# A change to a kernel

A Trainium2 kernel in raw Bass. Each change is traced through the code before it is run; then its result is given, and at the end why.

## The inputs

From the reference program:

~~~python
D_MODEL = 1024
BATCH = 1
SEQ = 256
DEPTH = 2
HEAD_DIM = 64
ATTN_Q_HEADS = 8
ATTN_KV_HEADS = 2
ATTN_GROUP = ATTN_Q_HEADS // ATTN_KV_HEADS
ATTN_WIDTH = ATTN_Q_HEADS * HEAD_DIM
ATTN_KV_WIDTH = ATTN_KV_HEADS * HEAD_DIM
WINDOW = 128
ATTN_BLOCK = 128
RWKV_HEADS = 8
RWKV_WIDTH = RWKV_HEADS * HEAD_DIM
DECAY_LORA = 64
ICLR_LORA = 64
GATE_LORA = 128
RWKV_SIZES = (RWKV_WIDTH, RWKV_WIDTH, RWKV_WIDTH, DECAY_LORA, ICLR_LORA, GATE_LORA)
RWKV_COLS = sum(RWKV_SIZES)
RWKV_LN_EPS = 64e-5
RET_HEADS = 8
RET_WIDTH = RET_HEADS * HEAD_DIM
RET_CHUNK = 128
ROPE_BASE = 10000.0
N_BRANCH = 3
IN_SIZES = (ATTN_WIDTH, ATTN_KV_WIDTH, ATTN_KV_WIDTH, RWKV_COLS,
            RET_WIDTH, RET_WIDTH, RET_WIDTH, RET_WIDTH, N_BRANCH * D_MODEL)
IN_WIDTH = sum(IN_SIZES)
D_FF = -((-8 * D_MODEL) // (3 * 256)) * 256
NORM_EPS = 1e-6
DEPTH_2 = 1
MIX_WIDTH = D_MODEL
MLSTM_WIDTH = MIX_WIDTH // 2
MLSTM_HEADS = 4
MLSTM_HEAD_DIM = MLSTM_WIDTH // MLSTM_HEADS
MLSTM_CHUNK = 128
def setup_inputs(seed=0):
    out = dict(first_inputs(seed))
    for name, value in second_inputs(seed + 1).items():
        if name != "x":
            out[name + "_2"] = value
    return out
def setup_inputs(seed=0):
    import zlib
    import numpy as np
    out = dict(_drawn_inputs(seed))
    spreads = {}
    factors = {'attn_q_norm_g': 8.0,
     'attn_k_norm_g': 8.0,
     'attn_sinks': 29.424,
     'rwkv_w2': 8.0,
     'rwkv_k_k': 7.343,
     'rwkv_k_a': 4.51,
     'rwkv_lnx_g': 4.644,
     'rwkv_lnx_b': 4.991,
     'b_ada_2': 2.696,
     'g_mix_2': 5.49,
     'conv_qk_b_2': 34.292,
     'mlstm_norm_g_2': 8.0,
     'conv_hy_b_2': 3.012,
     'hy_freq_2': 5.851,
     'hyena_norm_g_2': 8.0,
     'g_ffn_2': 5.645,
     'g_final_2': 8.007}
    for name, (base, spread) in spreads.items():
        noise = np.random.default_rng([zlib.crc32(name.encode()), seed]).standard_normal(out[name].shape)
        drawn = base * np.exp(spread * noise) if base else spread * noise
        out[name] = jnp.asarray(drawn.astype(out[name].dtype))
    for name, factor in factors.items():
        out[name] = (out[name] * factor).astype(out[name].dtype)
    return out
~~~

## The kernel

This version passes the check below. Parts that the changes do not touch are left out, as marked.

~~~python
import math
from contextlib import ExitStack
import numpy as np
import concourse.bass as bass
import concourse.mybir as mybir
from concourse.alu_op_type import AluOpType as ALU
F32 = mybir.dt.float32
U32 = mybir.dt.uint32
F32R = mybir.dt.float32r
ACT = mybir.ActivationFunctionType
AX = mybir.AxisListType.X
P = 128
T = 256
TT = T // P
D = 1024
KD = D // P
LAYERS = 2
HD = 64
# ... lines 19 to 31 left out
RW_BLOCKS = 14
H2, DH2 = 4, 128
EXPERTS, CAP, F_E = 16, 32, 2048
IN2 = 3600
# ... lines 36 to 42 stand in the diff
Q_ADA = [30, 31, 32, 33, 34, 37]
Q_COLS = 39
Q_MIX = [[35, 36, 38, 40], [41, 42, 43, 44], [45, 46, 47, 48]]
Q_OUT = N_PROJ + N_ADA + 1 + N_MIX
# ... lines 47 to 49 left out
S_ADA, S_MIX, S_OUT, S_FFN, S_DOWN = [15, 16, 17, 18, 19, 20], [21, 22, 23], 24, 26, 37
# ... lines 51 to 66 left out
BASE_LEVEL, LEVELS = 5, 7
BLOCK = 1 << BASE_LEVEL
# ... lines 69 to 74 left out
def part_count(l, n, half=1):
    before = sum(2 if m in TILED else 1 for m in SPLIT if m < n)
    return FIRST_PARTS - 1 + PARTS * l + before + (half + 1 if n in TILED else 1)
def low_count(l, n, half=1):
# ... lines 79 to 89 left out
PL_N = PL_SINK + 16
D_CS, D_CI, D_MASK, D_Z, D_SEL, D_IOTA, D_TOK, D_NT = 0, 1024, 2048, 3072, 3328, 3840, 4096, 4098
D_WORK, D_N = 3840, 4100
# ... lines 93 to 100 left out
def layer_constants():
# ... lines 102 to 106 left out
    half = HD // 2
# ... lines 108 to 166 left out
def pack_second(a):
    rows = lambda v: np.concatenate([v, np.zeros((P - v.shape[0],) + v.shape[1:], v.dtype)], axis=0)
    b = a["b_in_2"][0]
    bias = np.concatenate([b[:2048], b[2064:]])
# ... lines 171 to 176 left out
def build(nc, io):
    ctx = ExitStack()
    with ctx:
        place = {}
        def sb(name, shape):
            t = ctx.enter_context(nc.sbuf_tensor(name, shape, F32))
            place[name] = nc.sbuf_base - 4 * math.prod(shape[1:])
            return t
        def rounded(name, within, column, shape):
            return nc.alloc_sbuf_tensor_at(name, [P] + shape, F32R, offset=place[within] + 4 * column)
        def sem(name):
            return ctx.enter_context(nc.semaphore(name))
        ring = sb("ring", [P, RING, SLOT])
# ... lines 190 to 202 stand in the diff
        mod = sb("mod", [P, 48])
        bias = sb("bias", [P, 4])
        PS = ctx.enter_context(nc.psum_tensor("PS", [P, 8, 512], F32))
# ... lines 206 to 217 left out
        def banks(at, n, *dims):
            v = PS[:, at:at + n, :].rearrange("p a b -> p (a b)")
            if dims:
                m = 1
                for d in dims:
                    m *= d
                v = v[:, 0:m]
            if len(dims) == 2:
                v = v.rearrange("p (a b) -> p a b", b=dims[1])
            if len(dims) == 3:
                v = v.rearrange("p (a b c) -> p a b c", b=dims[1], c=dims[2])
            return v
# ... lines 230 to 237 left out
        XB = proj[:, B_LORA:B_LORA + 2, :].rearrange("p a b -> p (a b)").rearrange("p (i c) -> p i c", c=BLOCK // 2)
# ... lines 239 to 276 left out
        def high(n):
# ... lines 278 to 281 left out
            tile, first = (high_a, 0) if n < S_OUT else (high_f, S_FFN)
# ... lines 283 to 289 left out
        block_done = sem("block_done")
        const_loaded, par_loaded = sem("const_loaded"), sem("par_loaded")
        x_loaded, lora_loaded, con_loaded = sem("x_loaded"), sem("lora_loaded"), sem("con_loaded")
        bias_set, slot_freed = sem("bias_set"), sem("slot_freed")
# ... lines 294 to 322 left out
        def hrow(h):
            return slice(HD * (h % 2), HD * (h % 2) + HD)
        def matrix(t, h):
# ... lines 326 to 333 stand in the diff
        MASK2 = c2[:, D_MASK:D_MASK + 1024]
        FILT, KF = w_(0, TT, 4, 512), w_(4096, TT, 2, 2, 512)
        HYW3, DELTA = w_(8192, 2048), w_(10240, 2048)
# ... lines 337 to 346 left out
        VT2 = proj[:, 48:52, :].rearrange("p a b -> p (a b)").rearrange("p (a b) -> p a b", b=512)
        G4 = proj[:, 52:56, :]
        AA, NM, EMR, ZER = (proj[:, b:b + 2, :] for b in (0, 2, 4, 6))
# ... lines 350 to 380 stand in the diff
                return ring[:, at, :]
            return tri[:, 0:SLOT] if at == RING else more_slots[:, at - RING - 1, :]
        def place_full(m):
            return place_sems[PLACES[turn(m) % RING_E]]
# ... lines 385 to 398 stand in the diff
         sq2, ss2, std2, h2_ready, act2, dve2, conv_ready, conv_act, gate_rows, ln_rows, rows_ready, em_rows,
         m_tr, m_out, m_s, m_em, m_emo, m_arg, m_exp, m_w, m_num, m_h,
# ... lines 401 to 407 stand in the diff
        PLACE_BASE = [FULL2 + 32 * 5, FULL2 + 32 * 3, FULL2 + 32 * 4] + [0] * (RING_E - RING)
        def out_place(n):
            return (2, 2, 0, 0)[n]
# ... lines 411 to 414 left out
        def second_sync(sp, load, by_rows):
            for n in range(TWO_SLOTS):
                if n < RING:
                    sp.wait_ge(block_done, BASE2 - (RING - 1 - n))
                elif n < 8:
                    sp.wait_ge(block_done, BASE2 + 2 * (n - RING + 1))
                else:
                    sp.wait_ge(block_done, BASE2 + 12 + 2 * ((n - 8) // 2))
# ... lines 423 to 426 left out
                else:
                    s, half = out_place(n - 8), n % 2
                    by_rows(io["w_out_2"][0][:, 256 * (n - 8):256 * (n - 7)], s, 256, ring[:, s, 2048 * half:2048 * (half + 1)])
            def expert_load(e, n, m):
                if n < 8:
                    w = io[("w_gate_2", "w_up_2")[n // 4]][0][e]
                    rows = 2
                    w = w[rows * P * (n % 4):rows * P * (n % 4 + 1), :]
                else:
                    rows = 4
                    w = io["w_down_2"][0][e][rows * P * (n - 8):rows * P * (n - 7), :]
                sp.dma_start(expert_slot(m), w.rearrange("(p r) n -> p (r n)", r=rows)).then_inc(place_full(m), 16)
            def expert_half(e, dh, m):
                for d in (2, 3):
# ... lines 441 to 469 stand in the diff
                    sp.sem_inc(slot_freed, 1)
                    expert_load(PAIR * pair + m // EXPERT_SLOTS, m % EXPERT_SLOTS, m)
            for m in range(PAIR * EXPERT_SLOTS):
                sp.wait_ge(expert_slots, EXPERT_SLOTS * (EXPERTS - PAIR) + EXPERT_SLOTS + m - RING_E + 1)
                sp.sem_inc(slot_freed, 1)
                e, n = EXPERTS - PAIR + m // EXPERT_SLOTS, m % EXPERT_SLOTS
# ... lines 476 to 480 left out
            for n, last in enumerate(OUT_ENDS):
                k = slice(OUT_ENDS[n - 1] + 1 if n else 0, last + 1)
                sp.wait_ge(h2_ready, 2 * KD + 1 + n)
                sp.dma_start(y[:, k, :], hT[:, k, :]).then_inc(out_done, 16)
            sp.wait_ge(out_done, 16 * len(OUT_ENDS))
        def second_pool(pool):
            pool.wait_ge(layer_go, LAYERS)
        def second_tensor(pe):
            nt = nc.tensor
            def token_sums(bank, x, lo=0, hi=2, last=2):
                for t in range(TT):
                    for k in range(lo, hi):
                        mm = nt.matmul(PS[:, bank + t, 0:1], x[:, k, P * t:P * (t + 1)], ones[:, 0:1], start=(k == 0), stop=(k == last - 1))
                return mm
            def token_rows(bank):
                for t in range(TT):
                    mm = nt.transpose(PS[:, bank, T + P * t:T + P * (t + 1)], N_STAT[:, t:t + 1].broadcast_to([P, P]), ident)
                mm.then_inc(ss2, 1)
# ... lines 499 to 523 left out
            def project(lo, hi, scaled=None):
                for q in range(lo, hi):
                    n, half = q // 2, q % 2
# ... lines 527 to 610 left out
            def hyena():
                for o in range(2):
# ... lines 613 to 647 left out
                    for half in range(2):
                        back(half, 2, 4)
                        back(half + 2, 2, 4).then_inc(yt_ready, 1)
# ... lines 651 to 660 left out
            def out():
# ... lines 662 to 668 left out
                for k in range(4, KD):
                    pe.wait_ge(cat_ready, k - 2)
                    out_part(16, 0, k, k + 1)
                out_part(16, 1, 0, KD).then_inc(block_done, 1)
                out_part(17, 0, 4, KD)
                out_part(17, 1, 0, KD).then_inc(block_done, 1)
# ... lines 675 to 677 left out
            YB = [6, 7, 0, 1]
            def zero_banks(chosen):
                for b in chosen:
                    for t in range(TT):
                        mm = nt.matmul(PS[:, b, T * t:T * (t + 1)], ZERO, con[:, 0:T], start=True, stop=False, skip_group_check=True)
                return mm
            def route():
                for k in range(KD):
                    pe.wait_ge(h2_ready, KD + k + 1)
                    for t in range(TT):
# ... lines 688 to 694 stand in the diff
                        for b in range(4):
                            mm = nt.transpose(PS[:, 4 + i, P * b:P * (b + 1)], TOKENS[:, 4 * g + b, P * t:P * (t + 1)], ident)
                        mm.then_inc(tok2, 1)
                turned_tokens(0, 2)
                pe.wait_ge(rt_prob, 1)
                for t in range(TT):
# ... lines 701 to 709 stand in the diff
                for a in range(2):
# ... lines 711 to 727 stand in the diff
                for kk in range(2):
                    k = 2 * (n % 4) + kk
                    for j in range(4):
                        mm = nt.matmul(PS[32 * j:32 * j + 32, 2 + n // 4, :], x(k),
                                       w[:, F_E * kk + 512 * j:F_E * kk + 512 * (j + 1)], start=(k == 0), stop=(k == KD - 1))
                mm.then_inc(expert_slots, 1)
            def turned(e):
                pe.wait_ge(he_ready, e + 1)
                for c in range(4):
                    mm = nt.transpose(PS[:, 4, P * c:P * (c + 1)], HE[:, c::4], ident)
                mm.then_inc(ht_ready, 1)
                pe.wait_ge(ht_out, e + 1)
            def down_products(d, w):
                for dh in range(2):
                    for c in range(4):
                        mm = nt.matmul(PS[32 * c:32 * c + 32, 5 - dh, :], HTE[:, P * c + 32 * d:P * c + 32 * (d + 1)],
                                       w(D * c + 512 * dh), start=(d == 0), stop=(d == 3))
                mm.then_inc(expert_slots, 1)
# ... lines 746 to 754 stand in the diff
                for d in range(2, 4):
                    for c in range(4):
                        at = 512 * (4 * (d - 2) + c)
                        mm = nt.matmul(PS[32 * c:32 * c + 32, 5 - dh, :], HTE[:, P * c + 32 * d:P * c + 32 * (d + 1)],
                                       w[:, at:at + 512], start=False, stop=(d == 3))
                mm.then_inc(expert_slots, 1)
            def scatter(lo, hi):
                for b in range(lo, hi):
                    src = (YE, YE2)[b // 4]
# ... lines 764 to 802 stand in the diff
                down_half(pair, EXPERT_SLOTS + 10, 0)
                pe.wait_ge(ye_ready, 2 * e + 1)
                scatter(0, 2)
                pe.wait_ge(sq2, 4)
                token_sums(2, SQ2, 0, 2, KD)
                down_half(pair, EXPERT_SLOTS + 11, 1)
                scatter(2, 4)
                pe.wait_ge(ye_last, 1)
# ... lines 811 to 815 left out
                mm.then_inc(ss2, 1)
# ... lines 817 to 827 left out
            token_sums(2, SQ1[:, 0:8:7, :]).then_inc(ss2, 1)
# ... lines 829 to 834 left out
            pe.sem_inc(expert_slots, EXPERT_SLOTS)
            route()
            experts()
        def second_scalar(act):
            na = nc.scalar
            def root(n):
                act.wait_ge(ss2, (1, 3, 4)[n - 1])
                at = (2, 6, 2)[n - 1]
                na.activation(N_STAT, PS[:, at:at + TT, 0], ACT.Sqrt, bias=epsc, scale=1.0 / D).then_inc(std2, 1)
            def shifted():
                for k in range(KD):
                    act.wait_ge(h2_scaled, k + 1)
                    na.activation(hT[:, k, :], hT[:, k, :], ACT.Identity, bias=mod[:, k:k + 1]).then_inc(h2_ready, 1)
            def four_roots(n):
                act.wait_ge(r_ss, n)
                na.activation(G_STAT, PS[:, 2, 0:4 * TT], ACT.Sqrt, bias=epsc, scale=1.0 / P).then_inc(r_std, 1)
            def filter_loads():
                act.dma_start(HYW3[0:64, :], io["hy_w3_2"][0]).then_inc(two_loaded, 16)
                act.dma_start(DELTA, io["hy_deltas_2"].partition_broadcast(P).rearrange("p o n -> p (o n)")).then_inc(two_loaded, 16)
            def proj_out(lo, hi):
                for q in range(lo, hi):
                    act.wait_ge(block_done, BASE2 + q + 1)
                    at = IN2_BLOCKS[q // 2]
                    for b in range(2):
                        if at is None:
                            n = 2 * (q % 2) + b
                            ins = na.activation(G4[0:H2, n, :], PS[0:H2, q % 2, T * b:T * (b + 1)], ACT.Identity,
                                                bias=p2[0:H2, P2_BG + n:P2_BG + n + 1])
                        else:
                            n = at + 2 * (q % 2) + b
                            ins = na.activation(proj[:, n, :], PS[:, q % 2, T * b:T * (b + 1)], ACT.Sigmoid if at == 12 else ACT.Identity,
                                                bias=p2[:, P2_BIN + n:P2_BIN + n + 1])
                    ins.then_inc(act2, 1)
            def filter_windows(lo, hi):
                for i in range(lo, hi):
# ... lines 870 to 872 left out
                    na.activation(WIN[:, i % 2, :], DELTA[:, 512 * c:512 * (c + 1)], ACT.Exp, scale=c3[:, D_NT - D_WORK + t:D_NT - D_WORK + t + 1]).then_inc(f_win, 1)
            def filter_spectra(lo, hi):
                for i in range(lo, hi):
                    o, s, kt = i // 4, i // 2 % 2, i % 2
                    act.wait_ge(kf_ready, i + 1)
                    na.activation(KF[:, kt, o, s, :], PS[:, 4 + i % 4, :], ACT.Copy).then_inc(kf_out, 1)
            act.dma_start(c2, io["constants_2"][:, 0:D_WORK]).then_inc(two_loaded, 16)
# ... lines 880 to 892 left out
            na.activation(LF[0:H2], LF[0:H2], ACT.Exp, scale=-1.0).then_inc(ln_rows, 1)
            act.wait_ge(ln_rows, 1)
            na.activation(LF[0:H2], LF[0:H2], ACT.Ln, bias=onec[0:H2, :]).then_inc(ln_rows, 1)
# ... lines 896 to 901 left out
            for t in range(TT):
                na.activation(VT2[:, t, :], PS[:, 4 + t, :], ACT.Copy).then_inc(m_out, 1)
            act.wait_ge(rows_ready, 2)
            na.activation(EMR[0:H2], EMR[0:H2], ACT.Exp, scale=-1.0).then_inc(em_rows, 1)
            proj_out(8, 9)
            act.wait_ge(m_tr, 2)
            na.activation(small[:, 0:16], PS[:, 5, 0:16], ACT.Copy).then_inc(m_out, 1)
            for h in range(H2):
                act.wait_ge(m_em, h + 1)
                na.activation(EMS.rearrange("p a b -> p (a b)"), PS[:, 4, :], ACT.Copy).then_inc(m_emo, 1)
# ... lines 912 to 914 left out
            for o in range(2):
                for t in range(TT):
                    act.wait_ge(z_tr, 2 * o + t + 1)
                    na.activation(ZTOK[:, t, :], PS[:, 6 + t if o else (7, 0)[t], :], ACT.Copy).then_inc(z_out, 1)
                if o == 0:
                    act.wait_ge(m_h, H2)
                    na.activation(E2F, HS2, ACT.Square).then_inc(r_sq, 1)
# ... lines 922 to 928 stand in the diff
            root(2)
            na.activation(bias[:, 3:4], onec, ACT.Exp)
            act.wait_ge(rt_max, 1)
            na.activation(LOG, LOG, ACT.Exp).then_inc(rt_exp, 1)
# ... lines 933 to 944 stand in the diff
                act.wait_ge(ht_ready, e + 1)
                na.activation(HTE, PS[:, 4, :], ACT.Copy).then_inc(ht_out, 1)
            na.activation(bias[:, 3:4], onec, ACT.Sqrt)
            for n in range(4):
                x = slice(2 * n, 2 * n + 2)
                act.wait_ge(moe_sum, n + 1)
                na.activation(SQ2[:, x, :], xT[:, x, :], ACT.Square).then_inc(sq2, 1)
                if n == 0:
                    act.wait_ge(expert_slots, EXPERT_SLOTS * (EXPERTS + 1))
                    na.activation(YE2, PS[:, 4, :], ACT.Copy).then_inc(ye_last, 1)
            root(3)
        def second_vector(dve):
            nv = nc.vector
            count = [0]
            def link(ins):
                count[0] += 1
# ... lines 961 to 970 stand in the diff
                        ins.then_inc(sq2, 1)
            def token_roots(n):
                dve.wait_ge(std2, n)
                return nv.reciprocal(N_STAT, N_STAT)
# ... lines 975 to 1070 left out
            def group_norm(n, x, gain, at, gate):
                dve.wait_ge(r_wide, n)
                wide = banks((4, 6)[n - 1], 2, 4, T)
                for b in range(4):
                    ins = nv.scalar_tensor_tensor(hT[:, at + b, :], x[:, b, :], p2[:, gain + b:gain + b + 1], wide[:, b, :], ALU.mult, ALU.mult)
                    if gate is None:
                        ins.then_inc(cat_ready, 1)
                if gate is not None:
                    link(ins)
                    nv.tensor_tensor(hT[:, at:at + 4, :], hT[:, at:at + 4, :], gate, ALU.mult).then_inc(cat_ready, 1)
            def hyena():
                z = HX2[:, 8:12, :]
                dve.wait_ge(m_h, H2)
                for o in range(2):
                    for kt in range(TT):
                        dve.wait_ge(u2_ready, TT * o + kt + 1)
# ... lines 1087 to 1095 left out
                    for half in range(2):
                        dve.wait_ge(yt_ready, 2 * o + half + 1)
# ... lines 1098 to 1102 left out
                        nv.tensor_tensor(zh, zh, HX2[:, 4 * o + half:4 * o + 4:2, :], ALU.mult).then_inc(z_ready2, 1)
                        dve.wait_ge(z_ready2, 2 * o + half + 1)
# ... lines 1105 to 1112 left out
                group_norm(2, z, P2_HN, 4, None)
            def residual(n, signal, gate, bank):
                for b in range(2):
                    k = 2 * n + b
# ... lines 1117 to 1128 stand in the diff
                link(token_roots(2))
                dve.wait_ge(rt_logit, 1)
                for t in range(TT):
                    ins = nv.scalar_tensor_tensor(LOG[:, t, :], PS[:, 2 + t, 0:EXPERTS], N_STAT[:, t:t + 1], LOG_SHIFT, ALU.mult, ALU.add)
                link(ins)
                link(nv.tensor_reduce(m, LOG, AX, ALU.max))
                nv.tensor_tensor(LOG, LOG, wide(m), ALU.subtract).then_inc(rt_max, 1)
                nv.memset(ZERO, 0.0)
                dve.wait_ge(rt_exp, 1)
# ... lines 1138 to 1144 stand in the diff
                for g in range(groups):
                    v, ix = VAL[:, 8 * g:8 * g + 8], IDXU[:, 8 * g:8 * g + 8].bitcast(U32)
                    link(nv.max(v, AFF))
                    ins = nv.max_index(ix, v, AFF)
# ... lines 1149 to 1151 left out
                    if g == groups - 2:
                        ins.then_inc(topk_done, 1)
                        dve.wait_ge(topk_done, 1)
# ... lines 1155 to 1157 left out
                eye = ident[0:EXPERTS, 0:EXPERTS].unsqueeze(2).broadcast_to([EXPERTS, EXPERTS, CAP])
                nv.tensor_tensor(DIAG[0:EXPERTS, :].rearrange("p (e s) -> p e s", s=CAP), eye,
                                 IDXF.unsqueeze(1).broadcast_to([EXPERTS, EXPERTS, CAP]), ALU.mult).then_inc(diag_ready, 1)
# ... lines 1161 to 1171 stand in the diff
                        dve.wait_ge(moe_sum, k // 2 + 1)
                    ins = nv.tensor_scalar(hT[:, k, :], xT[:, k, :], p2[:, P2_GFIN + k:P2_GFIN + k + 1], None, ALU.mult)
# ... lines 1174 to 1183 stand in the diff
                    nv.tensor_scalar(GE, iota, IG[:, 0, at], IG[:, 1, at], ALU.is_equal, ALU.mult).then_inc(ge_ready, 1)
# ... lines 1185 to 1203 stand in the diff
                for n, b in enumerate((6, 7, 0, 1)):
                    dve.wait_ge(scattered, EXPERTS + n + 1)
                    residual(n, moe_sum, 40, b)
# ... lines 1207 to 1209 left out
            nv.tensor_tensor(SQ1[:, 7, :], xT[:, 7, :], xT[:, 7, :], ALU.mult).then_inc(sq2, 1)
# ... lines 1211 to 1214 left out
            dve.wait_ge(ss2, 2)
            for k in range(KD):
                nv.scalar_tensor_tensor(hT[:, k, :], xT[:, k, :], gs1[:, k:k + 1], PS[:, 2, T:2 * T], ALU.mult, ALU.mult).then_inc(h2_scaled, 1)
            filters()
            mlstm()
            hyena()
            for n in range(4):
# ... lines 1222 to 1228 stand in the diff
            dve.wait_ge(ss2, 5)
            for n, last in enumerate(OUT_ENDS):
                k = slice(OUT_ENDS[n - 1] + 1 if n else 0, last + 1)
                wide = PS[:, 4, T:2 * T].unsqueeze(1).broadcast_to([P, k.stop - k.start, T])
                nv.tensor_tensor(hT[:, k, :], hT[:, k, :], wide, ALU.mult).then_inc(h2_ready, 1)
        block = ctx.enter_context(nc.Block())
        @block.sync
        def _(sp):
            def load(slot, pieces):
                for dst, src in pieces:
                    sp.dma_start(dst, src).then_inc(ring_full[slot], 16)
            def by_rows(w, slot, cols, place=None):
                place = ring[:, slot, :] if place is None else place
# ... lines 1242 to 1246 left out
            for l in range(LAYERS):
                for n in range(LAYER_SLOTS):
                    if n >= RING:
                        sp.wait_ge(block_done, START + LAYER_BLOCKS * l + SLOT_DONE[n - RING])
                    else:
                        sp.wait_ge(block_done, START + LAYER_BLOCKS * l - (RING - 1 - n))
                    sp.sem_inc(slot_freed, 1)
# ... lines 1254 to 1256 left out
                    elif l + n == 0:
                        v = io["w_in"][0][:, IN_ORDER[0]:IN_ORDER[0] + 512].rearrange("(k p) n -> p k n", p=P)
                        r = ring[:, 0, :].rearrange("p (k n) -> p k n", n=512)
                        sp.dma_start(r[:, :, 0:256], v[:, :, 0:256]).then_inc(two_loaded, 16)
                        load(s, [(r[:, k:k + 4, 256:512], v[:, k:k + 4, 256:512]) for k in (0, 4)])
                    elif n < N_PROJ // 2:
                        by_rows(io["w_in"][l][:, IN_ORDER[n]:IN_ORDER[n] + 512], s, 512)
                        if (l, n) == (0, 1):
                            sp.dma_start(con[:, C_BD:], io["constants"][:, C_BD:]).then_inc(con_loaded, 16)
# ... lines 1266 to 1306 left out
        def _(pe):
# ... lines 1308 to 1407 left out
            def tile_part(l, q, b):
                n = q // 2
                out, w = PS[:, bank(l, q), T * b:T * (b + 1)], ring_low[:, n % RING, :]
                h, first = tile_high(q, b), tile_columns(q, b)
# ... lines 1412 to 1537 left out
            def rwkv_levels(l):
# ... lines 1539 to 1541 left out
                for lev in range(BASE_LEVEL, LEVELS):
                    last = lev == LEVELS - 1
# ... lines 1544 to 1787 left out
        def _(act):
# ... lines 1789 to 1829 left out
            def lora_outputs():
                for n, (dst, col) in enumerate(((X1, PL_W0), (AT, PL_A0))):
                    act.wait_ge(lora_done, n + 1)
                    for b in range(HB):
                        na.activation(dst[:, b, :], PS[:, 2 + 2 * n + b // 2, T * (b % 2):T * (b % 2 + 1)], ACT.Sigmoid,
                                      bias=par[:, col + b:col + b + 1]).then_inc(lora_out, 1)
# ... lines 1836 to 2004 left out
        def _(dve):
            nv = nc.vector
            count = [0]
            def link(ins):
                count[0] += 1
                ins.then_inc(vec_order, 1)
                dve.wait_ge(vec_order, count[0])
# ... lines 2012 to 2139 left out
            def solve(lo, hi):
                for j in range(lo, hi):
                    n, m = j // 2 + 1, BLOCK - 1 - j
                    t = solve_tmp[:, 0:m * n].rearrange("p (i c) -> p i c", c=n)
                    rest = XB[:, j + 1:BLOCK, 0:n]
# ... lines 2145 to 2339 left out
            def residual(l, q0, n, blocks, next_slots, m, gain):
                for i in range(n):
# ... lines 2342 to 2352 left out
                    elif i in (1, 3, 5):
                        pair = slice(i - 1, i + 1)
# ... lines 2355 to 2450 left out
def kernel(**inputs):
# ... lines 2452 to 2458 left out
    cond = np.zeros((P, KD, 64), a["c_2"].dtype)
# ... lines 2460 to 2469 left out
    io = {}
    for n, v in arrays.items():
        v = arrays[n] = np.ascontiguousarray(v)
        io[n] = nc.dram_tensor(f"in_{n}", v.shape, mybir.dt.from_np(v.dtype), kind="ExternalInput").ap()
    io["yT"] = nc.dram_tensor("out_yT", (D, T), F32, kind="ExternalOutput").ap()
# ... lines 2475 to 2477 left out
~~~

## The check

Each version is built for the chip and then run in the instruction-level simulator with its race detector on. The run must end, and the outputs must be finite and agree with the reference within bounds. A version can fail by a data race, a semaphore race, a deadlock, NaN or inf, wrong values, a read of memory that it has not written, or a refusal by the build. The simulator fills memory that was never written with NaN and refuses most reads of bytes that still belong to an earlier tile. The race detector takes semaphore waits and drains, with what follows from them, as order. Queue order serves between TensorE's matmuls and transposes, except in the row-tile case below; on another engine it does not order a compute instruction's write after an earlier compute instruction's read, whatever the distance. It also counts as data races, when nothing orders them, two engines on one PSUM bank and 32-partition quadrant, reads included; two matmuls from different row tiles of one tiling mode into one bank and quadrant; and two Pool instructions in which different Q7 cores both read or both write the same 16 partitions, the cores being counted from each operand's start partition. A wait on an engine's compute instruction covers its earlier compute instructions. Most reads of SBUF or PSUM bytes last written under another tensor's name are refused, padding included.

## Change 1, to the kernel above

~~~diff
--- before.py
+++ after.py
@@ -36,7 +36,7 @@
 RING, SLOT = 3, 4096
 PLACES = [3, 1, 5, 6, 7, 4, 2, 0]
 RING_E = len(PLACES)
-PAIR, EXTRA = 2, 8
+PAIR, EXTRA, EXTRAS = 2, 8, 4
 LAYER_SLOTS, TWO_SLOTS, EXPERT_SLOTS = 45, 12, 12
 START, TWO_BLOCKS = RING, 20
 N_PROJ, N_ADA, N_MIX, N_OUT, N_FFN, N_DOWN = 30, 6, 12, 4, 22, 8
@@ -190,13 +190,14 @@
         xT = sb("xT", [P, KD, T])
         hT = sb("hT", [P, KD, T])
         con = sb("con", [P, C_N])
+        proj = sb("proj", [P, 60, T])
+        lora = sb("lora", [P, 1024])
+        solve_tmp = sb("solve_tmp", [P, 144])
         par = sb("par", [P, PL_N])
-        lora = sb("lora", [P, 1024])
-        proj = sb("proj", [P, 60, T])
+        spare = sb("spare", [P, 5 * T - 1024 - 144 - PL_N])
         work = sb("work", [P, 16640])
         small = sb("small", [P, 64])
         tri = sb("tri", [P, 2 * TT * HEADS * P])
-        solve_tmp = sb("solve_tmp", [P, 144])
         stat = sb("stat", [P, 68])
         KK_STAT, ATT_STAT, LN_STAT, OC_STAT = stat[:, 0:16], stat[:, 16:36], stat[:, 36:52], stat[:, 52:68]
         cond = sb("cond", [P, KD, 64])
@@ -326,8 +327,8 @@
             return HEADS * t + HEADS // 2 * (h % 2) + h // 2
         c2 = w_(12288, D_WORK)
         c3 = cond.rearrange("p k n -> p (k n)")[:, 0:D_N - D_WORK]
+        wrt = cond.rearrange("p k n -> p (k n)")[:, 264:264 + KD * EXPERTS].rearrange("p (k e) -> p k e", e=EXPERTS)
         p2 = w_(16384, P2_N)
-        wrt = lora[:, 256:384].rearrange("p (k e) -> p k e", e=EXPERTS)
         hyw1, hyw2 = lora[0:33, 384:448], lora[0:64, 448:512]
         ARG, TRN = lora[0:64, 512:768], lora[0:64, 768:1024]
         CS, CI = (c2[:, c:c + 1024].rearrange("p (a s n) -> p a s n", s=2, n=T) for c in (D_CS, D_CI))
@@ -350,31 +351,35 @@
         ACOL = small[:, 0:16].rearrange("p (d t h) -> p d t h", t=TT, h=H2)
         gs1, gs2 = small[:, 16:24], small[:, 24:32]
         QK2, HX2 = proj[:, 28:36, :], proj[:, 36:48, :]
-        tok_high, tok_low = rounded("tok_high", "proj", 0, [TT, D]), rounded("tok_low", "proj", 49 * T, [TT, D])
-        XS = proj[:, 8:24, :].rearrange("p e (k s) -> p e k s", s=CAP)
-        XSE = proj[:, 24, :].rearrange("p (k s) -> p k s", s=CAP)
-        PICK = rounded("pick", "proj", 25 * T, [TT, 512])
-        GE = proj[:, 29, :]
         flat = lambda a: proj[:, a:a + 2, :].rearrange("p a b -> p (a b)")
-        HSE, HE, HTE, YE = flat(32), flat(34), flat(36), flat(38)
-        AFF = proj[0:EXPERTS, 40, :]
+        TOK = proj[:, 0:8, :].rearrange("p a b -> p (a b)").rearrange("p (t d) -> p t d", d=D)
+        PICK = cond.rearrange("p k n -> p (k n)")[:, 264:264 + TT * PAIR * CAP].rearrange("p (t s) -> p t s", s=PAIR * CAP)
+        GE = proj[:, 24, :]
+        ROW = flat(25)
+        XS = flat(27).rearrange("p (k s) -> p k s", s=PAIR * CAP)
+        HSE, HTE = flat(29), flat(31)
+        HE, YE, YE2 = HSE, HSE, HTE
+        ZERO = proj[:, 31, 0:P]
+        TOKENS = proj[:, 33:41, :]
+        AFF = proj[0:EXPERTS, 41, :]
         DIAG = flat(42)
         LOG = proj[:, 44, 0:32].rearrange("p (t e) -> p t e", e=EXPERTS)
         VAL, IDXU, IDXF = proj[0:EXPERTS, 45, 0:32], proj[0:EXPERTS, 45, 32:64], proj[0:EXPERTS, 45, 64:96]
         REP = proj[0:EXPERTS, 46, :].rearrange("p (a r s) -> p a r s", r=4, s=CAP)
-        IG = proj[:, 47, 0:32].rearrange("p (a e) -> p a e", e=EXPERTS)
-        ST4 = proj[:, 47, 32:64]
-        ZERO = proj[:, 48, 0:P]
-        SQ2, STD2, RSTD2 = proj[:, 48:56, :], proj[:, 40, :], proj[:, 41, :]
+        IG = small[:, 32:64].rearrange("p (a e) -> p a e", e=EXPERTS)
+        ST4 = stat[:, 40:40 + 2 * TT]
+        SQ_ROUTE, SQ2 = proj[:, 24:28, :], proj[:, 0:8, :]
         E2F = w_(0, 4, T)
         G_STAT = stat[:, 0:4 * TT]
         more_slots = w_(0, 4, SLOT)
-        YE2 = flat(30)
-        SQ1, TOKENS = proj[:, 50:58, :], proj[:, 16:24, :]
+        SQ1 = proj[:, 50:58, :]
         N_STAT, LOG_SHIFT, TOKEN_SHIFT = stat[:, 8:10], stat[:, 16:16 + EXPERTS], stat[:, 32:40]
-        extra = (con[:, 256:256 + SLOT // 2], hT[:, :, :].rearrange("p k t -> p (k t)"))
+        extra_a = proj[:, 8:24, :].rearrange("p a b -> p (a b)")
+        extra_b = nc.alloc_sbuf_tensor_at("extra_b", [P, SLOT], F32, offset=place["proj"] + 4 * 49 * T)
+        extra_c = proj[:, 33:49, :].rearrange("p a b -> p (a b)")
+        extra_halves = (con[:, 256:256 + SLOT // 2], hT[:, :, :].rearrange("p k t -> p (k t)"))
         def turn(m):
-            return m - 1
+            return m - EXTRAS
         def expert_slot(m):
             at = PLACES[turn(m) % RING_E]
             if at < RING:
@@ -385,14 +390,14 @@
         def expert_full(pair, m):
             return PLACE_BASE[PLACES[turn(m) % RING_E]] + 16 * (PAIR * EXPERT_SLOTS // RING_E * pair + turn(m) // RING_E + 1)
         def first_slot(m):
-            return m + 1 if m < EXTRA else m
+            return m + EXTRAS if m < EXTRA else m
         names2 = """two_loaded f_hid f_arg f_sin f_abs f_win f_h f_filt f_sum kf_ready kf_out
             sq2 ss2 std2 h2_ready act2 dve2 conv_ready conv_act gate_rows ln_rows rows_ready em_rows
             m_tr m_out m_s m_em m_emo m_arg m_exp m_w m_num m_h
             z_tr z_out u2_ready yf_ready yt_ready z_ready2 r_sq r_ss r_std r_rs r_wide cat_ready
             tok2 tok2_out tok2_low rt_logit rt_max rt_exp rt_prob rt_tr topk_done ix_ready ix_out diag_ready row_ready pick_ready xs_psum xs_out
             expert_slots xs_staged ge_ready hs_ready he_ready ht_ready ht_out ye_ready scattered
-            moe_sum vec2 out_done place6 place7 h2_scaled z_conv ye_last""".split()
+            moe_sum vec2 out_done place6 place7 h2_scaled z_conv ye_last extra_a_full extra_b_full extra_c_full""".split()
         again = list(L.values())
         S = {n: again[i - 1] if 0 < i <= len(again) else sem(n) for i, n in enumerate(names2)}
         (two_loaded, f_hid, f_arg, f_sin, f_abs, f_win, f_h, f_filt, f_sum, kf_ready, kf_out,
@@ -401,7 +406,7 @@
          z_tr, z_out, u2_ready, yf_ready, yt_ready, z_ready2, r_sq, r_ss, r_std, r_rs, r_wide, cat_ready,
          tok2, tok2_out, tok2_low, rt_logit, rt_max, rt_exp, rt_prob, rt_tr, topk_done, ix_ready, ix_out, diag_ready, row_ready, pick_ready, xs_psum, xs_out,
          expert_slots, xs_staged, ge_ready, hs_ready, he_ready, ht_ready, ht_out, ye_ready, scattered,
-         moe_sum, vec2, out_done, place6, place7, h2_scaled, z_conv, ye_last) = (S[n] for n in names2)
+         moe_sum, vec2, out_done, place6, place7, h2_scaled, z_conv, ye_last, extra_a_full, extra_b_full, extra_c_full) = (S[n] for n in names2)
         BASE2 = START + LAYERS * LAYER_BLOCKS
         FULL2 = 32 * LAYERS * LAYER_SLOTS // RING
         place_sems = ring_full + [place6, place7]
@@ -441,29 +446,37 @@
                     w = io["w_down_2"][0][e][4 * P * d:4 * P * (d + 1), 512 * dh:512 * (dh + 1)]
                     sp.dma_start(expert_slot(m)[:, 2048 * (d - 2):2048 * (d - 1)].rearrange("p (r n) -> p r n", n=512),
                                  w.rearrange("(p r) n -> p r n", r=4)).then_inc(place_full(m), 16)
-            for m in range(PAIR * EXPERT_SLOTS):
-                if m == 1:
-                    sp.wait_ge(block_done, BASE2 + 16)
-                elif m == 2:
-                    sp.wait_ge(yt_ready, 4)
-                elif m == 5:
-                    sp.wait_ge(r_ss, 2)
-                elif m == 6:
-                    sp.wait_ge(block_done, BASE2 + 18)
-                elif m == 7:
-                    sp.wait_ge(block_done, BASE2 + 20)
-                elif m > 2 * RING_E:
-                    sp.wait_ge(expert_slots, EXPERT_SLOTS + m - RING_E + 1)
-                    sp.sem_inc(slot_freed, 1)
-                elif m > EXTRA:
-                    sp.wait_ge(expert_slots, EXPERT_SLOTS + m - RING_E)
-                    sp.sem_inc(slot_freed, 1)
-                if m == EXTRA:
-                    w = io["w_down_2"][0][0][0:4 * P, :].rearrange("(p h r) n -> h p (r n)", h=2, r=2)
-                    sp.dma_start(extra[0], w[0]).then_inc(con_loaded, 16)
-                    sp.dma_start(extra[1], w[1]).then_inc(con_loaded, 16)
-                else:
-                    expert_load(m // EXPERT_SLOTS, m % EXPERT_SLOTS, first_slot(m))
+            def first_down(d):
+                return io["w_down_2"][0][0][4 * P * d:4 * P * (d + 1), :]
+            def first_load(n):
+                expert_load(0, n, first_slot(n))
+            whole = "(p r) n -> p (r n)"
+            first_load(0)
+            sp.wait_ge(block_done, BASE2 + 16)
+            first_load(1)
+            sp.wait_ge(cat_ready, 1)
+            sp.dma_start(extra_a, first_down(0).rearrange(whole, r=4)).then_inc(extra_a_full, 16)
+            sp.wait_ge(u2_ready, 2 * TT)
+            sp.dma_start(extra_b[:, :], first_down(1).rearrange(whole, r=4)).then_inc(extra_b_full, 16)
+            sp.wait_ge(yt_ready, 4)
+            for n in (2, 3, 4):
+                first_load(n)
+            sp.wait_ge(r_ss, 2)
+            first_load(5)
+            sp.wait_ge(block_done, BASE2 + 18)
+            first_load(6)
+            sp.wait_ge(block_done, BASE2 + 20)
+            first_load(7)
+            w = first_down(2).rearrange("(p h r) n -> h p (r n)", h=2, r=2)
+            for half, dst in enumerate(extra_halves):
+                sp.dma_start(dst, w[half]).then_inc(con_loaded, 16)
+            sp.wait_ge(ix_ready, 1)
+            sp.dma_start(extra_c, first_down(3).rearrange(whole, r=4)).then_inc(extra_c_full, 16)
+            for m in range(EXPERT_SLOTS, PAIR * EXPERT_SLOTS):
+                earlier = m - RING_E - EXTRAS if m < RING_E + EXPERT_SLOTS else m - RING_E
+                sp.wait_ge(expert_slots, EXPERT_SLOTS + earlier + 1)
+                sp.sem_inc(slot_freed, 1)
+                expert_load(m // EXPERT_SLOTS, m % EXPERT_SLOTS, m)
             with sp.Fori(1, EXPERTS // PAIR - 1) as pair:
                 for m in range(PAIR * EXPERT_SLOTS):
                     sp.wait_ge(expert_slots, PAIR * EXPERT_SLOTS * pair + EXPERT_SLOTS + m - RING_E + 1)
@@ -688,7 +701,7 @@
                         mm = nt.matmul(PS[:, 2 + t, 0:EXPERTS], TOKENS[:, k, P * t:P * (t + 1)], wrt[:, k, :], start=(k == 0), stop=(k == KD - 1))
                 mm.then_inc(rt_logit, 1)
                 pe.wait_ge(sq2, 3)
-                token_sums(6, SQ2).then_inc(ss2, 1)
+                token_sums(6, SQ_ROUTE).then_inc(ss2, 1)
                 def turned_tokens(lo, hi):
                     for i in range(lo, hi):
                         t, g = i // 2, i % 2
@@ -701,9 +714,10 @@
                     mm = nt.transpose(PS[0:EXPERTS, 3, P * t:P * (t + 1)], LOG[:, t, :], ident)
                 mm.then_inc(rt_tr, 1)
                 turned_tokens(2, 4)
-                pe.wait_ge(topk_done, 1)
                 pe.wait_ge(dve2, 4)
-                zero_banks(YB[2:3])
+                zero_banks(YB[2:4])
+                pe.wait_ge(tok2_out, 4)
+                zero_banks(YB[0:2]).then_inc(scattered, 1)
                 pe.wait_ge(diag_ready, 1)
                 nt.matmul(PS[:, 3, :], ones[0:EXPERTS, :], DIAG[0:EXPERTS, :], start=True, stop=True).then_inc(row_ready, 1)
                 pe.wait_ge(topk_done, 2)
@@ -711,17 +725,14 @@
                     mm = nt.matmul(PS[:, 2, EXPERTS * a:EXPERTS * (a + 1)], REP[:, a, :, :].rearrange("p a b -> p (a b)"),
                                    ident[0:EXPERTS, 0:EXPERTS], start=True, stop=True)
                 mm.then_inc(ix_ready, 1)
-                pe.wait_ge(tok2_low, 4)
-            def gather(lo, hi):
-                for k in range(lo, hi):
-                    if k >= 4:
-                        pe.wait_ge(xs_out, k - 3)
-                    for n in range(2 * TT):
-                        part, t = (tok_high, tok_low)[n % 2], n // 2
-                        if k == 0 and n % 2 == 0:
+            def gather(first):
+                for k in range(KD):
+                    for t in range(TT):
+                        if first and k == 0:
                             pe.wait_ge(pick_ready, t + 1)
-                        mm = nt.matmul(PS[:, 4 + k % 4, :], part[:, t, 2 * P * (k // 2) + k % 2:2 * P * (k // 2 + 1):2], PICK[:, t, :], start=(n == 0), stop=(n == 2 * TT - 1))
-                    mm.then_inc(xs_psum, 1)
+                        mm = nt.matmul(PS[:, 2, PAIR * CAP * k:PAIR * CAP * (k + 1)], TOK[:, t, 2 * P * (k // 2) + k % 2:2 * P * (k // 2 + 1):2],
+                                       PICK[:, t, :], start=(t == 0), stop=(t == TT - 1))
+                mm.then_inc(xs_psum, 1)
             def hidden(x, pair, m, n=None):
                 n, w = m % EXPERT_SLOTS if n is None else n, expert_slot(m)
                 pe.wait_ge(place_full(m), expert_full(pair, m))
@@ -746,9 +757,15 @@
             def down(pair, m):
                 pe.wait_ge(place_full(m), expert_full(pair, m))
                 down_products(m % EXPERT_SLOTS - 8, lambda c: expert_slot(m)[:, c:c + 512])
-            def down_extra():
+            def down_extras():
+                pe.wait_ge(extra_a_full, 16)
+                down_products(0, lambda c: extra_a[:, c:c + 512])
+                pe.wait_ge(extra_b_full, 16)
+                down_products(1, lambda c: extra_b[:, c:c + 512])
                 pe.wait_ge(con_loaded, 3 * 16)
-                down_products(0, lambda c: extra[c // 2048][:, c % 2048:c % 2048 + 512])
+                down_products(2, lambda c: extra_halves[c // 2048][:, c % 2048:c % 2048 + 512])
+                pe.wait_ge(extra_c_full, 16)
+                down_products(3, lambda c: extra_c[:, c:c + 512])
             def down_half(pair, m, dh):
                 w = expert_slot(m)
                 pe.wait_ge(place_full(m), expert_full(pair, m) + 16)
@@ -764,39 +781,39 @@
                     mm = nt.matmul(PS[:, YB[b // 2], T * (b % 2):T * (b % 2 + 1)], src[:, P * (b % 4):P * (b % 4 + 1)], GE,
                                    start=False, stop=False, skip_group_check=True)
                 mm.then_inc(scattered, 1)
-            def rest(e, pair, par, with_extra=False):
-                turned(e)
+            def staged(par):
+                return lambda k: XS[:, k, CAP * par:CAP * (par + 1)]
+            def rest(e, pair, par):
                 for n in range(8, EXPERT_SLOTS):
-                    if with_extra and n == EXTRA:
-                        down_extra()
-                    else:
-                        down(pair, EXPERT_SLOTS * par + n)
+                    down(pair, EXPERT_SLOTS * par + n)
                 pe.wait_ge(ye_ready, 2 * e + 2)
                 scatter(0, KD)
-            staged = lambda k: XSE[:, k, :]
             def expert(e, pair, par):
-                pe.wait_ge(xs_staged, e)
+                if par == 0:
+                    pe.wait_ge(xs_out, pair + 1)
                 for n in range(8):
-                    hidden(staged, pair, EXPERT_SLOTS * par + n)
+                    hidden(staged(par), pair, EXPERT_SLOTS * par + n)
+                turned(e)
+                if par:
+                    pe.wait_ge(pick_ready, pair + 4)
+                    gather(False)
                 rest(e, pair, par)
             def first_expert():
-                first = lambda k: XS[:, 0, k, :]
-                gather(0, 4)
+                gather(True)
                 pe.wait_ge(ix_out, 1)
-                for n in range(4):
-                    if n in (1, 2):
-                        gather(2 * n + 2, 2 * n + 4)
-                    pe.wait_ge(xs_out, 2 * n + 2)
-                    hidden(first, 0, first_slot(n), n)
-                for n in range(4, 8):
-                    hidden(first, 0, first_slot(n), n)
-                zero_banks(YB[3:4] + YB[0:2]).then_inc(scattered, 1)
-                rest(0, 0, 0, True)
+                pe.wait_ge(xs_out, 1)
+                for n in range(8):
+                    if n == 4:
+                        pe.wait_ge(pick_ready, 3)
+                    hidden(staged(0), 0, first_slot(n), n)
+                turned(0)
+                down_extras()
+                pe.wait_ge(ye_ready, 2)
+                scatter(0, KD)
             def last_expert():
                 e, pair = EXPERTS - 1, EXPERTS // PAIR - 1
-                pe.wait_ge(xs_staged, e)
                 for n in range(8):
-                    hidden(staged, pair, EXPERT_SLOTS + n)
+                    hidden(staged(1), pair, EXPERT_SLOTS + n)
                 turned(e)
                 for n in (8, 9):
                     down(pair, EXPERT_SLOTS + n)
@@ -922,7 +939,8 @@
                     four_roots(1)
             four_roots(2)
             na.activation(LOG_SHIFT, PS[:, 5, 0:EXPERTS], ACT.Copy)
-            na.activation(TOKEN_SHIFT, PS[:, 5, EXPERTS:EXPERTS + KD], ACT.Copy)
+            na.activation(TOKEN_SHIFT.rearrange("p (n a) -> p a n", a=2),
+                          PS[:, 5, EXPERTS:EXPERTS + KD].rearrange("p (a n) -> p a n", a=2), ACT.Copy)
             for k in range(KD):
                 act.wait_ge(dve2, k // 2 + 1)
                 na.activation(TOKENS[:, k, :], xT[:, k, :], ACT.Identity, scale=gs2[:, k:k + 1]).then_inc(h2_ready, 1)
@@ -933,12 +951,9 @@
             for i in range(4):
                 t, g = i // 2, i % 2
                 act.wait_ge(tok2, i + 1)
-                na.activation(tok_high[:, t, 512 * g:512 * (g + 1)], PS[:, 4 + i, :], ACT.Identity, scale=N_STAT[:, t:t + 1]).then_inc(tok2_out, 1)
+                na.activation(TOK[:, t, 512 * g:512 * (g + 1)], PS[:, 4 + i, :], ACT.Identity, scale=N_STAT[:, t:t + 1]).then_inc(tok2_out, 1)
             act.wait_ge(ix_ready, 1)
             na.activation(IG.rearrange("p a b -> p (a b)"), PS[:, 2, 0:32], ACT.Copy).then_inc(ix_out, 1)
-            for k in range(KD):
-                act.wait_ge(xs_psum, k + 1)
-                na.activation(XS[:, :, k, :], banks(4 + k % 4, 1, EXPERTS, CAP), ACT.Identity, bias=TOKEN_SHIFT[:, 4 * (k % 2) + k // 2:4 * (k % 2) + k // 2 + 1]).then_inc(xs_out, 1)
             with act.Fori(0, EXPERTS) as e:
                 act.wait_ge(expert_slots, EXPERT_SLOTS * e + EXPERT_SLOTS + 4)
                 na.activation(HSE, PS[:, 2, :], ACT.Silu).then_inc(hs_ready, 1)
@@ -961,10 +976,10 @@
                 ins.then_inc(vec2, 1)
                 dve.wait_ge(vec2, count[0])
             def add_squares(sq, n):
-                x = slice(2 * n, 2 * n + 2)
-                link(nv.tensor_tensor(sq[:, x, :], xT[:, x, :], xT[:, x, :], ALU.mult))
+                x, part = slice(2 * n, 2 * n + 2), slice(2, 4) if n else slice(0, 2)
+                link(nv.tensor_tensor(sq[:, part, :], xT[:, x, :], xT[:, x, :], ALU.mult))
                 if n:
-                    ins = nv.tensor_tensor(sq[:, 0:2, :], sq[:, 0:2, :], sq[:, x, :], ALU.add)
+                    ins = nv.tensor_tensor(sq[:, 0:2, :], sq[:, 0:2, :], sq[:, part, :], ALU.add)
                     if n < 3:
                         link(ins)
                     else:
@@ -1117,12 +1132,6 @@
                     ins = nv.scalar_tensor_tensor(xT[:, k, :], PS[:, bank, T * b:T * (b + 1)], mod[:, gate + k:gate + k + 1], xT[:, k, :],
                                                   ALU.mult, ALU.add)
                 ins.then_inc(signal, 1)
-            def low_tokens(lo, hi):
-                for i in range(lo, hi):
-                    t, c = i // 2, slice(512 * (i % 2), 512 * (i % 2) + 512)
-                    dve.wait_ge(tok2_out, i + 1)
-                    nv.scalar_tensor_tensor(tok_low[:, t, c], PS[:, 4 + i, :], N_STAT[:, t:t + 1], tok_high[:, t, c].bitcast(F32),
-                                            ALU.mult, ALU.subtract).then_inc(tok2_low, 1)
             def route():
                 m, s = ST4[:, 0:TT], ST4[:, TT:2 * TT]
                 wide = lambda a: a.unsqueeze(2).broadcast_to([P, TT, EXPERTS])
@@ -1138,7 +1147,6 @@
                 link(nv.tensor_reduce(s, LOG, AX, ALU.add))
                 link(nv.reciprocal(s, s))
                 nv.tensor_tensor(LOG, LOG, wide(s), ALU.mult).then_inc(rt_prob, 1)
-                low_tokens(0, 1)
                 dve.wait_ge(rt_tr, 1)
                 link(nv.tensor_copy(AFF, PS[0:EXPERTS, 3, 0:T]))
                 groups = CAP // 8
@@ -1161,11 +1169,12 @@
                 for a, src in enumerate((IDXF, VAL)):
                     ins = nv.tensor_copy(REP[:, a, :, :], src.unsqueeze(1).broadcast_to([EXPERTS, 4, CAP]))
                 ins.then_inc(topk_done, 1)
-                low_tokens(1, 4)
                 dve.wait_ge(row_ready, 1)
                 for t in range(TT):
-                    nv.tensor_scalar(PICK[:, t, :], PS[:, 3, :], c3[:, D_TOK - D_WORK + t:D_TOK - D_WORK + t + 1], None, ALU.is_equal)\
-                        .then_inc(pick_ready, 1)
+                    picked(t, PS[:, 3, 0:PAIR * CAP]).then_inc(pick_ready, 1)
+                nv.tensor_copy(ROW, PS[:, 3, :]).then_inc(pick_ready, 1)
+            def picked(t, slots):
+                return nv.tensor_scalar(PICK[:, t, :], slots, c3[:, D_TOK - D_WORK + t:D_TOK - D_WORK + t + 1], None, ALU.is_equal)
             def gained(lo, hi):
                 for k in range(lo, hi):
                     if k % 2 == 0:
@@ -1174,10 +1183,14 @@
                 link(ins)
             def experts():
                 iota = c3[:, 0:T]
-                def stage(e):
-                    dve.wait_ge(expert_slots, EXPERT_SLOTS * e + 8)
-                    nv.tensor_scalar(XSE.rearrange("p k s -> p (k s)"), XS[:, e, :, :].rearrange("p k s -> p (k s)"), 1.0, None, ALU.mult)\
-                        .then_inc(xs_staged, 1)
+                def pick(pair):
+                    for t in range(TT):
+                        ins = picked(t, ROW[:, bass.ts(pair, PAIR * CAP)])
+                    ins.then_inc(pick_ready, 1)
+                def stage(pair):
+                    dve.wait_ge(xs_psum, pair + 1)
+                    nv.tensor_tensor(XS, banks(2, 1, KD, PAIR * CAP), TOKEN_SHIFT.unsqueeze(2).broadcast_to([P, KD, PAIR * CAP]), ALU.add)\
+                        .then_inc(xs_out, 1)
                 def gates(e):
                     dve.wait_ge(scattered, e + 1)
                     at = bass.ts(e, 1)
@@ -1185,19 +1198,28 @@
                     dve.wait_ge(expert_slots, EXPERT_SLOTS * e + EXPERT_SLOTS + 8)
                     dve.wait_ge(hs_ready, e + 1)
                     nv.tensor_tensor(HE, HSE, PS[:, 3, :], ALU.mult).then_inc(he_ready, 1)
-                def middle(e):
-                    gates(e)
+                def outputs(e):
                     dve.wait_ge(expert_slots, EXPERT_SLOTS * e + 2 * EXPERT_SLOTS)
                     nv.tensor_copy(YE, PS[:, 5, :]).then_inc(ye_ready, 1)
                     nv.tensor_copy(YE2, PS[:, 4, :]).then_inc(ye_ready, 1)
                 dve.wait_ge(ix_out, 1)
-                dve.wait_ge(xs_out, KD)
-                middle(0)
-                with dve.Fori(1, EXPERTS - 1) as e:
-                    stage(e)
-                    middle(e)
+                stage(0)
+                pick(1)
+                gates(0)
+                outputs(0)
+                gates(1)
+                stage(1)
+                outputs(1)
+                with dve.Fori(1, EXPERTS // PAIR - 1) as pair:
+                    pick(pair + 1)
+                    gates(PAIR * pair)
+                    outputs(PAIR * pair)
+                    gates(PAIR * pair + 1)
+                    stage(pair + 1)
+                    outputs(PAIR * pair + 1)
                 last = EXPERTS - 1
-                stage(last)
+                gates(last - 1)
+                outputs(last - 1)
                 gates(last)
                 dve.wait_ge(expert_slots, EXPERT_SLOTS * last + 2 * EXPERT_SLOTS - 1)
                 nv.tensor_copy(YE, PS[:, 5, :]).then_inc(ye_ready, 1)
@@ -1222,7 +1244,7 @@
                 dve.wait_ge(block_done, BASE2 + 16 + n + 1)
                 residual(n, dve2, 16, OUT_BANK[n])
                 dve.wait_ge(dve2, n + 1)
-                add_squares(SQ2, n)
+                add_squares(SQ_ROUTE, n)
             route()
             experts()
             token_roots(3).then_inc(sq2, 1)
~~~

### Trace

1. The hunks in order.
- Constants: `EXTRAS = 4` is added.
- Buffers: `proj`, `lora`, `solve_tmp`, `par` become neighbours, followed by `spare`.
- `wrt` moves from `lora` to `cond` columns 264 to 391.
- The second block's views are remapped, among them `TOK`, `PICK`, `ROW`, `XS`, `HSE`/`HE`/`YE`, `HTE`/`YE2`, `TOKENS`, `IG`, `ST4`, `SQ_ROUTE`, `SQ2`, and `extra_a`, `extra_b`, `extra_c`.
- `turn` and `first_slot` shift by 4, and three `extra_*_full` semaphores are added.
- SP: the first-pair loads are rewritten.
- PE: `route` zeroes banks earlier; `gather` writes bank 2 and covers one pair; `down_extras`, `expert` and `first_expert` are rewritten.
- ACT: `TOKEN_SHIFT` is permuted, `TOK` replaces `tok_high`, and the `XS` evacuation goes.
- DVE: the low tokens go; `picked`, `ROW`, `pick` and `outputs` are added, and `stage` is rewritten.

2. Does `extra_b` fit its span? It starts at block 49 and covers 16 blocks, to block 65. `proj` ends at block 60; `lora` 1024 + `solve_tmp` 144 + `par` + `spare` is set to 5·256 = 1280, which is five blocks. By this count it fits. PL_N is `PL_SINK + 16`, and PL_SINK's value is on left-out lines; `spare` needs PL_N below 112. `extra_b` is written by its own DMA and read under its own name in `down_extras`, after `extra_b_full` 16.

3. Does the permuted `TOKEN_SHIFT` match its old use? The old index for k was `4 * (k % 2) + k // 2`. The new copy puts source 4a+n at destination 2n+a. For k=5, n=2 and a=1, so the source is 6, and the old formula gives 4+2=6. It agrees, and `stage` adds entry k to slot row k.

4. Buffer overlaps. `SQ_ROUTE` blocks 24 to 27 share with `GE` 24, `ROW` 25-26 and `XS` 27-28. The last reader of `SQ_ROUTE` is `token_sums(6, SQ_ROUTE)`, which signals `ss2`. PE later signals `row_ready`, after which `ROW` is written, so that order holds. `PICK` overwrites `wrt`: `wrt` is last read before `rt_logit`, and DVE waits `rt_logit` long before `picked`. `ZERO` (31) overlaps `HTE` (31-32): its matmuls precede `ht_ready` on the in-order PE.

5. `extra_c` covers blocks 33 to 48, where `TOKENS`, `AFF`, `DIAG`, `LOG`, `VAL`, `IDXU`, `IDXF` and `REP` lie. SP waits `ix_ready` 1, which is attached to the last REP matmul. All PE reads of those precede it, and DVE's last touch, the `REP` copies and their source reads, comes before `topk_done` 2, which PE awaited. This one is ordered.

6. Expert-loop counts. `pick_ready`: two picks and `ROW` give 3, then `pick(1)` gives 4. Expert 1 has pair 0 and waits `pair + 4` = 4. A middle pair 3: `pick(4)` brings 7, and the wait is 7. The last gather is in pair 6, waiting 10; `pick(7)` brings 10. `xs_psum` reaches pair+1 for `stage(pair)`, and `xs_out` reaches pair+1 for `expert`. DVE's order gates(1), stage(1), outputs(1) matches PE's hidden, turned, gather, rest, so no cycle shows.

7. Does a later `gather(False)` collide in bank 2 with readers of the hidden products? It follows `turned(e)`, which waits `he_ready` e+1. DVE waited `hs_ready` e+1, which is attached to ACT's Silu read of bank 2. So the read is over. The next `hidden` of bank 2 waits `xs_out`, after DVE's `stage` read. These rounds are sound.

8. Accumulation inside bank 2: each `k` uses columns 64k to 64k+63, with `start=(t == 0)`. The Trainium skill's PSUM page says such a start clears the written-bits of the whole bank, not data. Group k ends with t=1 before group k+1 starts, so finished sums stand. Eight groups fill exactly 512 columns.

9. The first gather: who else uses bank 2 then? The end of PE's `route` writes `PS[:, 2, EXPERTS * a:...]`, columns 0 to 31, with `mm.then_inc(ix_ready, 1)`. ACT does `act.wait_ge(ix_ready, 1)` and then copies `PS[:, 2, 0:32]` into `IG`, incrementing `ix_out`. PE next enters `first_expert`:
`gather(True)`
`pe.wait_ge(ix_out, 1)`
The wait stands after the gather. Previously the gather filled banks 4 to 7, and `ix_out` guarded the first `hidden` into bank 2. Now `gather(True)` itself writes bank 2, and its k=0 group lands in columns 0 to 63, over the very 32 columns ACT reads.

10. Does another wait order it? The only waits in `gather(True)` are `pick_ready` 1 and 2. DVE's `route` gives these after `dve.wait_ge(row_ready, 1)`, which PE raised before the REP matmuls. DVE waits `ix_out` only in `experts`, after `pick_ready` 3. So `pick_ready` 1 and 2 carry nothing about ACT's copy; they may even be met before `ix_ready`. The removed `pe.wait_ge(tok2_low, 4)` concerned DVE and gave no such order either. ACT's earlier `tok2_out` is given before its `ix_ready` wait. No path from ACT's copy reaches PE before the first gather; `ix_out` is awaited too late. The body of `experts` on PE is left out; the printed `first_expert` places its guard after the gather.

11. Consequence: matmul writes to bank 2, all four quadrants, are unordered with ACT's read of the same bank and the same bytes. The PSUM page calls for guarding by bank and quadrant, and the check counts this as a data race. If the gather won, `IG` would also hold token values, but the unordered access is met first.

12. Remaining places. `zero_banks(YB[2:4])` hits banks 0 and 1 after `dve2` 4, when the residual reads are done. `YB[0:2]`, banks 6 and 7, comes after `tok2_out` 4, when ACT's reads of them are done. `picked` and `ROW` read bank 3; `hidden` n=4 writes it after `pick_ready` 3. All are guarded.

13. Weighing: loads, counts and overlaps hold on the printed lines. The first gather into bank 2 against ACT's `IG` copy is ordered by nothing, on every schedule. The forecast is a data race on that bank.

Verdict before the run: it fails with a data race (chance of passing: 5 in 100).

### Result

The version failed with a data race.

~~~text
PsumBankConflict: PSUM bank conflict (core 0): PE WRITE(PS) and the earlier Activation READ(PS) both use PSUM bank 2, partitions 0-31, and nothing orders them: the earlier instruction is Activation instruction #425 and engine PE is only synchronized with Activation instructions through #424.
Prior Instruction I-11613 : ACT Activation wait:S[att_kv]>=1 out=[dt.float32@small_set+32:[[64, 128], [1, 32]]] in=[dt.float32@PS_set+1024:[[4096, 128], [1, 32]], 0, 1, 0] func=ActivationFunctionType.Copy  update:S[sc_ready]++1
Current Instruction I-9885 :  PE Matmult wait:S[p_ready]>=1 out=[dt.float32@PS_set+1024:[[4096, 128], [1, 64]]] in=[dt.float32@cond_set+264:[[512, 128], [1, 64]], dt.float32@proj_set:[[15360, 128], [2, 128]]] start_tensor_calc=True stop_tensor_calc=False tile_size=(128, 128) tile_position=(0, 0) 
~~~

## Trying a fix

Steps 9 and 10 found this fault. The PE write of columns 0 to 63 at `PS_set+1024` (bank 2) is the k=0 gather; Activation #425 is the 32-column `IG` copy, and PE is synchronized through #424. The wait on `ix_out` must precede `gather(True)`. A like gap, `ROW` copied and reread by `pick(1)`, gets a `pick_ready` 3 wait.

~~~diff
--- before.py
+++ after.py
@@ -800,6 +800,6 @@
                 rest(e, pair, par)
             def first_expert():
+                pe.wait_ge(ix_out, 1)
                 gather(True)
-                pe.wait_ge(ix_out, 1)
                 pe.wait_ge(xs_out, 1)
                 for n in range(8):
@@ -1204,4 +1204,5 @@
                     nv.tensor_copy(YE2, PS[:, 4, :]).then_inc(ye_ready, 1)
                 dve.wait_ge(ix_out, 1)
+                dve.wait_ge(pick_ready, 3)
                 stage(0)
                 pick(1)
~~~

`ix_out` is raised by the `IG` copy itself, which needs only `ix_ready` and earlier work, so PE can await it before the gather without a cycle. The DVE wait asks for three increments that DVE has already issued, and `pick(1)` adds the fourth only afterwards. No count or buffer changes. The remaining risk is a second fault in the remapped buffers, chiefly where `extra_a`, `extra_b` or `small` meet users on left-out lines. Chance of passing: 84 in 100.

The patched version passed the check.

The run confirms that the two waits together satisfy the check; the patched version was not run on a chip. The `ix_out` wait cures the bank conflict and keeps the whole change. It gives up the overlap of the first gather with ACT's `IG` copy. The `pick_ready` 3 wait orders the `ROW` copy before `pick(1)`, but no run tested it alone, so its need is read from the code.

## Why change 1 failed

The rule comes from the check: two engines on one PSUM bank and 32-partition quadrant need an order between them, reads included.

Before the change the gather filled banks 4 to 7, and `ix_out` stood ahead of the first `hidden`, the next writer of bank 2.

A chip would be exposed to harm: the Trainium skill's PSUM page reports an error and wrong read data when a TensorE write meets a ScalarE read there. A gather that wins also replaces the indices and the gate values that the copy is to take. Chip: not run.

The trace in hindsight. The forecast was right. Steps 9 and 10 decided it. Step 13's "loads, counts and overlaps hold on the printed lines" is too broad: `pick(1)` reads `ROW`, and no printed DVE wait orders it after the copy that raises `pick_ready` to 3; `xs_psum` 1 implies only `pick_ready` 2. The patched version adds that wait; the failing run reported the bank conflict and says nothing of `pick(1)`. Step 2 left PL_N open, since PL_SINK's value is on left-out lines; the build that reached the simulator settles that the space fits.

To carry over. When a change moves matmul output to another PSUM bank, find the earlier reads and writes of that bank by other engines in the same 32-partition quadrants, and check that some order after them stands before the first new write, not only before the matmul that used to be the bank's next writer.
